# A change to a kernel

A Trainium2 kernel in raw Bass. Each change is traced through the code before it is run; then its result is given, and at the end why.

## The inputs

From the reference program:

~~~python
D_MODEL = 1024
BATCH = 1
SEQ = 512
DEPTH = 2
N_META = 16
GRID_W = 64
Q_BLOCK = 128
HEAD_DIM = 64
A_HEADS = D_MODEL // 256
A_VDIM = 2 * HEAD_DIM
B_HEADS = D_MODEL // 128
B_KV_HEADS = 2
C_HEADS = D_MODEL // 64
C_KV_HEADS = 2
WINDOW = 128
D_FF = 4 * D_MODEL
REL_BUCKETS = 32
REL_MAX_DIST = 128
REL_HEADS = A_HEADS + C_HEADS
ROPE_THETA = 10000.0
ROPE_AXIS_DIM = HEAD_DIM // 2
EPS = 1e-6
NEG_INF = -1e30
N_EVEN = (DEPTH + 1) // 2
N_ODD = DEPTH // 2
A_Q = A_HEADS * 2 * HEAD_DIM
A_K = A_HEADS * 2 * HEAD_DIM
A_V = A_HEADS * A_VDIM
B_Q = B_HEADS * HEAD_DIM
B_K = B_KV_HEADS * HEAD_DIM
B_V = B_KV_HEADS * HEAD_DIM
EVEN_SPLITS = (A_Q, A_Q + A_K, A_Q + A_K + A_V, A_Q + A_K + A_V + B_Q, A_Q + A_K + A_V + B_Q + B_K)
EVEN_IN = A_Q + A_K + A_V + B_Q + B_K + B_V
EVEN_MIX = A_HEADS * A_VDIM + B_HEADS * HEAD_DIM
C_Q = C_HEADS * HEAD_DIM
C_K = C_KV_HEADS * HEAD_DIM
ODD_SPLITS = (C_Q, C_Q + C_K)
ODD_IN = C_Q + 2 * C_K
ODD_MIX = C_HEADS * HEAD_DIM
def setup_inputs(seed=0):
    out = dict(first_inputs(seed))
    for name, value in second_inputs(seed + 1).items():
        if name != "x":
            out[name + "_2"] = value
    return out
def setup_inputs(seed=0):
    import zlib
    import numpy as np
    out = dict(_drawn_inputs(seed))
    spreads = {}
    factors = {'qk_norm': 8.0,
     'sinks': 8.0,
     'g_mix_2': 3.339,
     'a_re_2': 200.0,
     'a_im_2': 77.696,
     'log_dt_2': 95.704,
     'b_re_2': 148.32,
     'b_im_2': 155.528,
     'c_re_2': 154.752,
     'c_im_2': 137.104,
     'g_ffn_2': 3.1}
    for name, (base, spread) in spreads.items():
        noise = np.random.default_rng([zlib.crc32(name.encode()), seed]).standard_normal(out[name].shape)
        drawn = base * np.exp(spread * noise) if base else spread * noise
        out[name] = __import__('jax').numpy.asarray(drawn.astype(out[name].dtype))
    for name, factor in factors.items():
        out[name] = (out[name] * factor).astype(out[name].dtype)
    return out
~~~

## The kernel

This version passes the check below. Parts that the changes do not touch are left out, as marked.

~~~python
from contextlib import ExitStack, contextmanager
import math
import numpy as np
import concourse.bass as bass
from concourse import mybir
F32 = mybir.dt.float32
F32R = mybir.dt.float32r
I32 = mybir.dt.int32
ALU = mybir.AluOpType
ACT = mybir.ActivationFunctionType
AX_X = mybir.AxisListType.X
ds = bass.ds
P = 128
D_MODEL = 1024
SEQ = 512
N_META = 16
LEN = SEQ + N_META
HALF = LEN // 2
LEAD = 512 - HALF
DT = D_MODEL // P
EPS = 1e-6
NEG = -1e30
MLP_HALF = 16
D_FF = 4096
FFN = 2816
FFN_TILES = FFN // P
# ... lines 27 to 37 left out
RING = LAG + 1
# ... lines 39 to 50 left out
def shape_constants():
# ... lines 52 to 64 left out
    cols = np.concatenate([np.tile(np.arange(64), 8), np.zeros(N_META)]).astype(np.float32)
# ... lines 66 to 79 left out
class Tally:
    def __init__(self, eng, sems, split=False):
        self.split = split
        self.eng, self.sems, self.n, self.i, self.per = eng, sems, {}, None, {}
    def at(self, name, back=0):
        v = self.n.get(name, 0) - back
        assert v > 0, name
        if self.i is None or not self.per.get(name, 0):
            return v
        v = self.i * self.per[name] + v
        if self.split:
            v = self.eng.to_reg(v)
            self.eng.wait_ge(self.sems[name], 1)
        return v
    def due(self, name, back=0):
        return self.n.get(name, 0) > back
    def up(self, name, by=1):
        self.saw(name, by)
        return by
    def saw(self, name, by=1):
        self.n[name] = self.n.get(name, 0) + by
    @contextmanager
    def loop(self, turns, per):
        before = dict(self.n)
# ... lines 104 to 118 left out
           "hi": n, "lo": n, "unit_used": n - tiles}
# ... lines 120 to 122 left out
class Projection:
    def __init__(self, name, step, steps, body, peel=0, tail=0, order=None, **more):
        self.order = order
        self.name, self.step, self.steps, self.body, self.peel = name, step, steps, body, peel
        units = {len(t) for t in step}
        self.count = steps * sum(len(t) for t in step)
        self.turns = (steps - peel * body - tail) // body
        self.tail = steps - (peel + self.turns) * body
        self.more = {k: v * body for k, v in more.items()}
        assert len(units) == 1 or self.turns <= 1
        self.tiles, self.units = len(step) * body, units.pop()
    def run(self, T, emit):
        for n in range(self.peel):
            emit(n * self.body, self.body)
        at = self.peel * self.body
        if self.turns > 1:
            with T.loop(self.turns, per_turn(self.tiles, self.units, **self.more)) as i:
                emit(i * self.body + at, self.body)
            T.unit += (self.turns - 1) * self.tiles * self.units
            if T.has_tiles:
                T.ring[""] += (self.turns - 1) * self.tiles
        elif self.turns == 1:
            emit(at, self.body)
        at += self.turns * self.body
        for n in range(self.tail):
            emit(at + n, 1)
# ... lines 149 to 151 left out
        self.done = []
def transposed_blocks_program(nc, a, out):
# ... lines 154 to 162 left out
    w_ple_gate, w_ple_proj = kview(a["w_ple_gate_2"][0]), kview(a["w_ple_proj_2"][0])
    def mlp_up(i, half):
        return Projection(f"up{i}{half}", [[(w_up[i], half * MLP_HALF * P, 0, 8, ("hn", "hn2")[i])]], MLP_HALF, 4,
                          peel=1 if i else 4, hidden_full=1, hidden_hi=1, hidden_lo=1)
    def mlp_down(i, half):
        more = dict(h_hi=1, h_lo=1, square=1, sumsq=1) if half else {}
        if half and i:
            more = dict(h_hi=1, h_lo=1, square=1, sumsq=1, square2=1, sumsq2=1)
        k0 = half * MLP_HALF
        return Projection(f"down{i}{half}", [[(w_down[i], 0, k0, 8, ("mid", "mr")[i]),
                                               (w_down[i], 0, k0 + 8, 8, ("mid", "mr")[i])]], DT, 2,
                          peel=4 if i == half == 0 else 1, **more)
    prep = dict(h_hi=1, h_lo=1, square=1, sumsq=1)
    even_in = Projection("even_in", [[(w_in_even, 0, 0, 8, "hn")]], 17, 4, peel=4,
                         order=[12, 13, 14, 15, 16, 17, 8, 9, 10, 11, 0, 4, 1, 5, 2, 6, 3])
# ... lines 178 to 193 left out
    for m in range(DT):
        MID += [("gate_ssm", m, 0), ("glu_a", m, 0), ("glu_b", m, 0)]
        mid_step += [[(w_in_2, GATE_COL + D_MODEL + m * P, 0, 8, "hn2")],
                     [(w_glu_a, m * P, 0, 4, "y2", w_glu_b)], []]
    for m in range(0, DT, 2):
        MID += [("gate_attn", m, 0), ("gate_attn", m + 1, 0), ("attn", m, 0), ("attn", m + 1, 0)]
        mid_step += [[(w_in_2, GATE_COL + m * P, 0, 8, "hn2")], [(w_in_2, GATE_COL + (m + 1) * P, 0, 8, "hn2")],
                     [(w_attn_proj, m * P, 0, 4, "attn2", w_attn_proj[:, :, P:])], []]
    middle = Projection("middle", mid_step, 1, 1)
    SPREAD_AT = [(kind, n) for n in (5, 6) for kind in ("gate_ssm", "glu_a", "glu_b")]
    out_2 = Projection("out_2", [[(w_out_2, 0, 0, 8, "mixed")]], DT, 4, peel=1, **prep)
    ffn_in = Projection("ffn_in", [[(w_gate, 0, 0, 8, "hn2")], [(w_ffn_up, 0, 0, 8, "hn2")]], FFN_TILES, 2, peel=1,
# ... lines 206 to 221 stand in the diff
    ctx = ExitStack()
    with ctx:
        def sb(stack, name, shape, dt=F32):
            return stack.enter_context(nc.sbuf_tensor(name, shape, dt))[tuple(slice(None) for _ in shape)]
        h = sb(ctx, "h", [P, DT, LEN])
        raw = sb(ctx, "raw", [P, 4, 8, P])
# ... lines 228 to 230 left out
        ones = sb(ctx, "ones", [P, P])
        blockones = sb(ctx, "blockones", [P, P])
        gains = sb(ctx, "gains", [P, 72])
        small = sb(ctx, "small", [P, 8])
        sumsq = sb(ctx, "sumsq", [P, LEN])
        rstd = sb(ctx, "rstd", [P, LEN])
        sq = sb(ctx, "sq", [P, 2, LEN])
        stat = sb(ctx, "stat", [P, RING, 8])
# ... lines 239 to 243 left out
        eps, lam_neg, subln, eps_sq = (small[:, n:n + 1] for n in range(4))
# ... lines 245 to 247 left out
        with ExitStack() as s:
            hr_hi = sb(s, "hr_hi", [P, DT, SEQ], F32R)
            hr_lo = sb(s, "hr_lo", [P, DT, SEQ], F32R)
# ... lines 251 to 364 left out
        with ExitStack() as s:
            ffn_hi = sb(s, "ffn_hi", [P, FFN_TILES, SEQ], F32R)
            ffn_lo = sb(s, "ffn_lo", [P, FFN_TILES, SEQ], F32R)
            hid_2 = sb(s, "hid_2", [P, 2, 3, SEQ])
            p_in = sb(s, "p_in", [P, 4, 256])
            p_hi = sb(s, "p_hi", [P, 2, SEQ], F32R)
            p_lo = sb(s, "p_lo", [P, 2, SEQ], F32R)
        with ExitStack() as s:
            out_t = sb(s, "out_t", [P, DT, SEQ])
            out_sb = sb(s, "out_sb", [P, 4, D_MODEL])
        acc = [ctx.enter_context(nc.psum_tensor(f"acc{b}", [P, 2, 512], F32))[:, :, :] for b in range(2)]
        both = ctx.enter_context(nc.psum_tensor("tps", [P, 2, 512], F32))[:, :, :]
        tps = [both[:, b, :] for b in range(2)]
        ops_ = [ctx.enter_context(nc.psum_tensor(f"ops{b}", [P, 512], F32))[:, :] for b in range(2)]
# ... lines 379 to 387 left out
        sems = {n: ctx.enter_context(nc.semaphore(n)) for n in (
# ... lines 389 to 393 left out
            "t_full0", "t_full1", "t_stored0", "t_stored1",
            "o_full0", "o_full1", "o_stored0", "o_stored1",
            "sumsq", "square", "rstd", "head_square",
            "h_hi", "h_lo",
            "hidden_full", "hidden_hi", "hidden_lo",
            "gate", "gated", "mixed_hi", "mixed_lo",
            "negmax", "exp", "recip", "eps_rows", "scaled", "probs", "p_full", "p_stored", "metas",
            "dve", "act",
            "ident_in", "head_norms", "head_sums", "consts", "ends_out0", "ends_out1", "x_in", "x_rest", "meta_in", "gain_in", "vec_in", "vecs", "ssm_par", "ssm_tab", "ssm_out", "ssm_kern",
            "bias_rows", "bias_out", "bias_a_out", "bands_out", "lead_out", "bias_in", "lam", "lam_sum", "tok_root", "diag",
            "sink_key", "cleared", "rope_in", "swap_ready", "rot_in", "roped", "kswap_in", "keys_packed", "vmeta_in", "q_metas",
# ... lines 405 to 413 stand in the diff
            return buf[:, m:m + 1] if isinstance(m, int) else buf[:, ds(m, 1)]
        flat = [t.rearrange("p f n -> p (f n)") for t in acc]
        flat_t = both.rearrange("p f n -> p (f n)")
        acc1 = [t[:, LEAD:LEAD + LEN] for t in flat]
        acc2 = [t[:, 0, :] for t in acc]
        def real(t):
            return t[:, 0:SEQ]
        SRC = {"hn": (hn_hi, hn_lo, LEN), "mix": None, "mid": (mid_hi, mid_lo, LEN), "hn2": (hr_hi, hr_lo, SEQ), "hq": (hn_hi, hn_lo, SEQ), "mr": (mr_hi, mr_lo, SEQ),
               "attn2": (att_hi, att_lo, SEQ), "y2": (y_hi, y_lo, SEQ), "mixed": (mixed_hi, mixed_lo, SEQ),
               "ffn": (ffn_hi, ffn_lo, SEQ), "p": (p_hi, p_lo, SEQ)}
# ... lines 424 to 486 left out
        A_METAS.sums, A_METAS.squares = dens[:, 0:2, 4, 0], dens[:, 3, 4, 0:1]
        A_METAS.bias = [bias_m[:]] * 2
# ... lines 489 to 493 left out
        A_METAS.part = lambda x: x.rearrange("p (h m) -> p h m", m=32)[:, :, 0:N_META]
# ... lines 495 to 519 left out
        B_METAS.bias = [zeros[:]] * 2
# ... lines 521 to 523 left out
        B_METAS.part = lambda x: x.rearrange("p (v c) -> p v c", v=2)[:, :, 0:32].rearrange(
            "p v (j m) -> p v j m", j=2)
# ... lines 526 to 535 left out
        C_PAIRS, WINDOWS, at = [], [], 0
        for t in range(4):
            lo, hi = max(t - 1, 0), min(t + 2, 4)
            WINDOWS.append((at, lo * P, (hi - lo) * P))
            at += LEAD_2 + (hi - lo) * P
        for i in range(8):
            for t in range(4):
                p = Pair()
                c0, p.nq = q_cols(t)
                lo, hi = max(t - 1, 0), min(t + 2, 4)
# ... lines 546 to 567 left out
        def start(eng):
            T = Tally(eng, sems, split=eng is nc.scalar or eng is nc.sync)
# ... lines 570 to 572 left out
        def take(T, kind):
            b = T.ring[kind] % 2
            T.ring[kind] += 1
            return b
        def result(T, kind=""):
            b = take(T, kind)
            T.saw(f"{kind}full{b}")
            return b
        def others(T, kind=""):
            b = take(T, kind)
            T.saw(f"{kind}full{b}")
            T.saw(f"{kind}stored{b}")
            return b
        @block.sync
        def _(sp):
            T = start(sp)
            def load(dst, src, name):
                sp.dma_start(dst, src).then_inc(sems[name], T.up(name, 16))
            def load_x(half):
                c = slice(512 * half, 512 * half + 512)
                for t in range(4):
                    load(xin[:, t, c], a["x"][0, t * P:(t + 1) * P, c], ("x_in", "x_rest")[half])
            load_x(0)
            def units(pj, hooks={}, between={}):
                def emit(m0, n):
                    for at in range(n):
                        at = m0 + at
                        m = pj.order[at] if pj.order else at
                        for t, tl in enumerate(pj.step):
                            for w, c0, k0, kt, _, *more in tl:
                                slot = T.unit % 4
                                if T.due("lo", 3):
# ... lines 605 to 612 stand in the diff
                                between[t]()
                        if isinstance(at, int) and at in hooks:
                            hooks[at]()
                pj.run(T, emit)
            def setup_loads():
                load(onehot[:], a["c_onehot"], "consts")
                load(table[:], a["rel_table"], "consts")
                load(band_row[:], a["c_band"].to_broadcast((20, 512)), "consts")
                load(blockones[:], a["c_block"], "consts")
                load(rope[:], a["c_rope"], "rope_in")
                load(lamv[:].rearrange("p a b -> p (a b)"),
# ... lines 624 to 696 left out
            def mask_load():
                load(masks[:], a["c_masks"], "tab_in")
                load(sel[:], a["c_sel"], "tab_in")
            def ends_load(ri):
# ... lines 701 to 704 left out
                load(ends_w[:, ri].rearrange("p a b -> p (a b)"), ends_d[ri], "tab_in")
            units(middle, between={5: position_load, 6: mask_load, 7: lambda: ends_load(0), 8: lambda: ends_load(1)})
            units(out_2)
            def load_p():
                T.saw("rstd")
                sp.wait_ge(sems["rstd"], T.at("rstd"))
# ... lines 711 to 719 stand in the diff
        @block.gpsimd
        def _(pool):
            T = start(pool)
            def low(slot, part):
                T.saw("hi")
                pool.wait_ge(sems["hi"], T.at("hi"))
                nc.gpsimd.tensor_tensor(w_lo[:, part], raw[:, slot], w_hi[:, part].bitcast(F32),
                                              ALU.subtract).then_inc(sems["lo"], T.up("lo"))
# ... lines 728 to 738 left out
            def normalise(pairs, place):
                for s, p in enumerate(pairs, place):
                    for a, _ in p.carried(ops_[0]):
# ... lines 742 to 744 left out
                        nc.gpsimd.tensor_scalar(a.dest, a.dest, a.squares, None, ALU.mult).then_inc(
# ... lines 746 to 760 left out
        def _(pe):
            T = start(pe)
            mm = nc.tensor.matmul
            def open_(kind=""):
                b = take(T, kind)
                if T.due(f"{kind}stored{b}"):
                    pe.wait_ge(sems[f"{kind}stored{b}"], T.at(f"{kind}stored{b}"))
                return b
            def close(ins, b, kind=""):
                ins.then_inc(sems[f"{kind}full{b}"], T.up(f"{kind}full{b}"))
                T.saw(f"{kind}stored{b}")
            def next_weights():
                part = T.unit % 2
                T.saw("lo")
                pe.wait_ge(sems["lo"], T.at("lo"))
                T.unit += 1
                return part
            def three(out, part, k, x_hi, x_lo, first, last):
                mm(out, w_hi[:, part, k, :], x_hi, start=first, stop=False)
                mm(out, w_hi[:, part, k, :], x_lo, start=False, stop=False)
                return mm(out, w_lo[:, part, k, :], x_hi, start=False, stop=last)
# ... lines 782 to 815 left out
            def unit(b, kt, k0, src, first, last, ready=None, again=False, ahead=None, begun=None):
# ... lines 817 to 827 left out
                    pe.wait_ge(sems["lo"], T.at("lo"))
# ... lines 829 to 844 left out
            def project(pj, source=None, ready=None, after_first=None, after={}, after_tile=None, ahead=(), begun=None):
                if ready:
                    T.saw(*ready)
                at_first, ahead = [ready, after_first, begun], list(ahead)
                def emit(m0, n):
                    for m in range(n):
                        for t, tl in enumerate(pj.step):
                            b = at_first[2].b if at_first[2] else open_()
                            k = 0
                            if not tl:
                                _, _, _, kt, src, _ = before[0]
                                close(unit(b, kt, 0, SRC[src], True, True, again=True), b)
                            before = tl
                            for u, (w, c0, k0, kt, src, *_) in enumerate(tl):
                                last = u == len(tl) - 1
                                ins = unit(b, kt, k, source or SRC[src], u == 0, last, at_first[0],
                                           ahead=ahead.pop(0) if ahead else None, begun=at_first[2])
                                k += kt
                                if last:
                                    close(ins, b)
                                else:
                                    ins.then_inc(sems["unit_used"], T.up("unit_used"))
                            if at_first[1]:
                                at_first[1]()
                            at_first[:] = None, None, None
                            if after_tile:
                                after_tile(t)
                        if isinstance(m0, int) and m0 + m in after:
                            after[m0 + m]()
                pj.run(T, emit)
# ... lines 875 to 883 left out
                pe.wait_ge(sems["sumsq"], T.at("sumsq"))
# ... lines 885 to 887 left out
            def transposes(kind, pairs):
                b = open_(kind)
                for out, x, k in pairs:
                    t = (tps if kind == "t_" else ops_)[b]
                    ins = nc.tensor.transpose(out(t), x, ident[k:k + x.shape[0], k:k + x.shape[0]])
                close(ins, b, kind)
            def attend(pairs, metaT, fill, drain):
# ... lines 895 to 920 left out
                def turn(s):
# ... lines 922 to 931 left out
                    unit = ident[0:p.nq, 0:p.nq]
# ... lines 933 to 945 left out
                def values(s):
                    p = pairs[s]
                    pe.wait_ge(sems["p_stored"], copied_0 + s + 1)
                    b, last = p.b, len(p.tiles[0])
                    def weights(o, k):
                        return probsT_1[:, s % 2, o, k, :] if k < last else metaT[:, s % 2, 0 if p.joint else o, :]
                    if p.differ:
                        for k in range(last + 1):
                            for rows, v in p.v:
                                ins = mm(ops_[b][rows, 0:v[k].shape[1]], weights(1, k)[:, rows], v[k],
                                         start=k == 0, stop=k == last)
                    else:
                        for sums in (p.sums_of[n:n + 2] for n in range(0, len(p.sums_of), 2)):
                            for k in range(last + 1):
                                for o, rows, queries, to in sums:
                                    ins = mm(ops_[b][rows, to], p.v[o][k], weights(o, k)[:, queries],
                                             start=k == 0, stop=k == last)
                    close(ins, b, "o_")
# ... lines 964 to 1058 left out
            H_LO = ("h_lo", DT)
# ... lines 1060 to 1239 left out
            def both_stats():
                T.saw("sumsq", DT + 1)
                pe.wait_ge(sems["sumsq"], T.at("sumsq"))
# ... lines 1243 to 1248 left out
                close(mm(ops_[b][:], ones[:], real(sumsq), start=True, stop=True), b, "o_")
            project(middle, None, H_LO, both_stats, after_tile=middle_after)
            project(out_2, None, ("mixed_lo", DT))
            project(ffn_in, None, H_LO, second_stats)
            T.saw("p_in", 16)
            pe.wait_ge(sems["p_in"], T.at("p_in"))
            for c in range(2):
                transposes("t_", [(lambda t, q=q: t[:, q * P:(q + 1) * P], p_in[:, q, c * P:(c + 1) * P], 0)
                                  for q in range(4)])
            project(ffn_down, None, ("hidden_lo", FFN_TILES))
            T.saw("p_split", 2)
# ... lines 1260 to 1287 stand in the diff
            fn = nc.scalar.activation
            def wait_last():
                kind = f"full{(T.ring[''] - 1) % 2}"
                if T.due(kind):
                    act.wait_ge(sems[kind], T.at(kind))
            early, left_over = [], []
            def next_hi(within):
                if early:
                    early.clear()
                    return
                n = T.unit + 1
                if n == N_UNITS:
                    return
                T.saw(f"raw{n % 4}", 16 * loads[n])
                act.wait_ge(sems[f"raw{n % 4}"], T.at(f"raw{n % 4}"))
                if within:
                    act.wait_ge(sems["unit_used"], T.at("unit_used"))
                else:
                    wait_last()
                fn(w_hi[:, n % 2], raw[:, n % 4], ACT.Copy).then_inc(sems["hi"], T.up("hi"))
            def project(pj, duty=None, own=(), first=None, second=None, carry=False):
# ... lines 1309 to 1342 left out
            def stored(b):
                act.wait_ge(sems[f"stored{b}"], T.at(f"stored{b}"))
            def all_stored(kind=""):
                for b in range(2):
                    act.wait_ge(sems[f"{kind}stored{b}"], T.at(f"{kind}stored{b}"))
            def squares(m, n, second, fresh=None):
                v = real if second else (lambda t: t)
                if T.due("sumsq", 1):
                    act.wait_ge(sems["sumsq"], T.at("sumsq", 1))
                fn(v(sq[:, n % 2, :]), v(tile(h, m)), ACT.Square).then_inc(sems["square"], T.up("square"))
                T.saw("sumsq")
            def norm_tile(m, n, g0, second):
                v = real if second else (lambda t: t)
                fn(tile(hr_hi if second else hn_hi, m), v(tile(h, m)), ACT.Copy, scale=col(gains, m + g0)).then_inc(
                    sems["h_hi"], T.up("h_hi"))
                squares(m, n, second)
            def root_of(b, out, in_, count):
                act.wait_ge(sems[f"full{b}"], T.at(f"full{b}"))
                fn(out, in_, ACT.Sqrt, bias=eps, scale=1.0 / count).then_inc(sems[f"stored{b}"], T.up(f"stored{b}"))
# ... lines 1362 to 1385 left out
            def dma(dst, src, name):
                act.dma_start(dst, src).then_inc(sems[name], T.up(name, 16))
# ... lines 1388 to 1396 left out
            def attend(pairs, metaT):
                n, last_square, ring_0 = len(pairs), None, T.ring["o_"]
# ... lines 1399 to 1417 left out
                    fn(metaT[0:rows, s % 2, which, 0:p.nq], meta, ACT.Copy).then_inc(sems["metas"], T.up("metas"))
                    for a, x in p.carried(ops_[b]):
                        fn(a.mixed[0], a.part(x), ACT.Copy, scale=subln).then_inc(sems["metas"], T.up("metas"))
# ... lines 1421 to 1427 left out
                for s in range(n + LAG):
# ... lines 1429 to 1434 left out
                    if s >= LAG + 2 and pairs[s - LAG - 2].differ:
                        squares_of(s - LAG - 2)
                        if not pairs[s - LAG - 1].differ:
                            last_square = s
# ... lines 1439 to 1474 left out
            fn(small[:, 6:7], eps, ACT.Sqrt).then_inc(sems["metas"], T.up("metas"))
# ... lines 1476 to 1479 left out
            fn(w_hi[:, 0], raw[:, 0], ACT.Copy).then_inc(sems["hi"], T.up("hi"))
# ... lines 1481 to 1510 left out
            def even_duty(m, s, t, b):
# ... lines 1512 to 1515 left out
                if 1 <= m <= 5:
# ... lines 1517 to 1520 left out
                    for c, w in ((0, HALF), (HALF, HALF)):
                        o = result(T, "o_")
                        act.wait_ge(sems[f"o_full{o}"], T.at(f"o_full{o}"))
                        fn(root_e[:, x % 2, c:c + w], ops_[o][:, 0:w], ACT.Sqrt, bias=eps,
                           scale=1.0 / 64).then_inc(sems[f"o_stored{o}"], T.up(f"o_stored{o}"))
# ... lines 1526 to 1638 left out
                    fn(small[:, 6:7], small[:, 6:7], ACT.Exp, scale=0.0).then_inc(sems["metas"], T.up("metas"))
# ... lines 1640 to 1741 left out
            def middle_tile(m, s, t, b):
# ... lines 1743 to 1777 left out
                G = gtmp[:, n % 2]
                if kind in ("gate_ssm", "gate_attn"):
                    stored(b)
                    fn(G[:, 0, :], G[:, 0, :], ACT.Sigmoid).then_inc(sems["gate"], T.up("gate"))
# ... lines 1782 to 1802 left out
                if kind == "glu_b":
                    act.wait_ge(sems[f"full{b}"], T.at(f"full{b}"))
                    if n >= 2:
                        act.wait_ge(sems["gated"], T.at("gated", 1))
                    fn(G[:, 1, :], acc2[b], ACT.Sigmoid).then_inc(sems[f"stored{b}"], T.up(f"stored{b}"))
# ... lines 1808 to 1817 left out
                if kind == "attn":
                    T.saw("gated")
                    act.wait_ge(sems["gated"], T.at("gated"))
                    fn(mixed_hi[:, n, :], G[:, 0, :], ACT.Copy).then_inc(sems["mixed_hi"], T.up("mixed_hi"))
            project(middle, middle_tile, own=[t for t, x in enumerate(MID) if x[0] == "glu_b"], first=both_stats)
            residual(out_2, 48, True)
            def ffn(m, s, t, b):
                G = hid_2[:, s % 2]
                if t == 0:
                    stored(b)
                    fn(G[:, 1, :], G[:, 0, :], ACT.Sigmoid).then_inc(sems["gate"], T.up("gate"))
                else:
                    T.saw("hidden_full", 2)
                    act.wait_ge(sems["hidden_full"], T.at("hidden_full"))
                    fn(tile(ffn_hi, m), G[:, 2, :], ACT.Copy).then_inc(sems["hidden_hi"], T.up("hidden_hi"))
            def round_p():
                for c in range(2):
                    b = result(T, "t_")
                    act.wait_ge(sems[f"t_full{b}"], T.at(f"t_full{b}"))
                    fn(p_hi[:, c, :], tps[b][:], ACT.Copy).then_inc(sems["p_split"], T.up("p_split"))
                    T.saw(f"t_stored{b}")
            project(ffn_in, ffn, first=second_stats, carry=True)
            left_over.append(round_p)
            def down(m, s, t, b):
                stored(b)
# ... lines 1843 to 1878 stand in the diff
            T = start(dve)
            v = nc.vector
            def step(ins):
                ins.then_inc(sems["dve"], T.up("dve"))
                dve.wait_ge(sems["dve"], T.at("dve"))
            def project(pj, duty=None, own=()):
                def emit(m0, n):
                    for s in range(n):
                        for t, tl in enumerate(pj.step):
                            for u in range(len(tl)):
                                T.saw("hi")
                                T.saw("lo")
                                if u:
                                    T.saw("unit_used")
                            b = take(T, "")
                            T.saw(f"full{b}")
                            if t in own:
                                T.saw(f"stored{b}")
                            duty(m0 + s, s, t, b)
                pj.run(T, emit)
            def store(ins, b):
                ins.then_inc(sems[f"stored{b}"], T.up(f"stored{b}"))
# ... lines 1901 to 1910 left out
            def add_square(n, second):
                r = real if second else (lambda t: t)
                T.saw("square")
                dve.wait_ge(sems["square"], T.at("square"))
                dve.wait_ge(sems["sumsq"], T.at("sumsq"))
                v.tensor_tensor(r(sumsq), r(sumsq), r(sq[:, n % 2, :]), ALU.add).then_inc(
                    sems["sumsq"], T.up("sumsq"))
            def clear_sum():
                v.memset(sumsq[:], 0.0).then_inc(sems["sumsq"], T.up("sumsq"))
            def stats(second):
                for _ in range(1 if second else 2):
                    b = others(T, "o_")
                    dve.wait_ge(sems[f"o_stored{b}"], T.at(f"o_stored{b}"))
                r = real(rstd) if second else rstd[:]
                v.reciprocal(r, r).then_inc(sems["rstd"], T.up("rstd"))
                dve.wait_ge(sems["rstd"], T.at("rstd"))
            def by_rstd(dst):
                def duty(m, s, t, b):
                    dve.wait_ge(sems[f"full{b}"], T.at(f"full{b}"))
                    store(v.tensor_tensor(tile(dst, m), acc1[b], rstd[:], ALU.mult), b)
                return duty
            def odd_queries(m, s, t, b):
                dve.wait_ge(sems[f"full{b}"], T.at(f"full{b}"))
# ... lines 1934 to 1940 left out
            def odd_keys(m, s, t, b):
                dve.wait_ge(sems[f"full{b}"], T.at(f"full{b}"))
                to = qkv_o[:, DT + 1, :] if m else k_o[:, 0:LEN]
                store(v.tensor_tensor(to, acc1[b], rstd[:], ALU.mult), b)
            def residual(pj, g0, second, twice=False):
# ... lines 1946 to 1949 left out
                def duty(m, s, t, b):
                    dve.wait_ge(sems[f"full{b}"], T.at(f"full{b}"))
                    if second:
                        hm = real(tile(h, m))
                        store(v.tensor_tensor(hm, hm, acc2[b], ALU.add), b)
                    else:
                        hm = tile(h, m)
# ... lines 1957 to 1965 left out
            def attend(pairs, last_unit):
# ... lines 1967 to 1995 left out
                def outputs(s):
# ... lines 1997 to 2003 left out
                    else:
                        hi, lo = p.dest
# ... lines 2006 to 2095 left out
                dve.wait_ge(sems["t_stored0"], T.at("t_stored0"))
                dve.wait_ge(sems["t_stored1"], T.at("t_stored1"))
# ... lines 2098 to 2182 left out
                dve.wait_ge(sems["t_stored0"], T.at("t_stored0"))
                dve.wait_ge(sems["t_stored1"], T.at("t_stored1"))
# ... lines 2185 to 2606 left out
                dve.wait_ge(sems["t_stored0"], T.at("t_stored0"))
                dve.wait_ge(sems["t_stored1"], T.at("t_stored1"))
# ... lines 2609 to 2649 left out
            def middle_tile(m, s, t, b):
                kind, n, x = MID[t]
                G = gtmp[:, n % 2]
# ... lines 2653 to 2705 left out
                    dve.wait_ge(sems["gate"], T.at("gate"))
# ... lines 2707 to 2720 left out
                if kind == "glu_b":
                    dve.wait_ge(sems[f"stored{b}"], T.at(f"stored{b}"))
                    dve.wait_ge(sems[f"stored{1 - b}"], T.at(f"stored{1 - b}"))
                    v.tensor_tensor(mix_ssm[:, n, :], G[:, 0, :], G[:, 1, :], ALU.mult).then_inc(
                        sems["gated"], T.up("gated"))
# ... lines 2726 to 2735 left out
                if kind == "attn":
                    dve.wait_ge(sems["dve"], T.at("dve"))
                    dve.wait_ge(sems[f"stored{b}"], T.at(f"stored{b}"))
                    v.tensor_tensor(G[:, 0, :], G[:, 0, :], mix_ssm[:, n, :], ALU.add).then_inc(
                        sems["gated"], T.up("gated"))
# ... lines 2741 to 2747 left out
            def ffn(m, s, t, b):
                G = hid_2[:, s % 2]
                dve.wait_ge(sems[f"full{b}"], T.at(f"full{b}"))
                store(v.tensor_tensor(G[:, 2 * t, :], acc2[b], real(rstd), ALU.mult), b)
                if t:
                    T.saw("gate")
                    dve.wait_ge(sems["gate"], T.at("gate"))
                    v.tensor_tensor(G[:, 1, :], G[:, 1, :], G[:, 0, :], ALU.mult).then_inc(
                        sems["hidden_full"], T.up("hidden_full"))
                    dve.wait_ge(sems["hidden_full"], T.at("hidden_full"))
                    dve.wait_ge(sems[f"stored{b}"], T.at(f"stored{b}"))
                    v.tensor_tensor(G[:, 2, :], G[:, 2, :], G[:, 1, :], ALU.mult).then_inc(
# ... lines 2760 to 2762 left out
                    v.tensor_tensor(tile(ffn_lo, m), G[:, 2, :], tile(ffn_hi, m).bitcast(F32), ALU.subtract).then_inc(
                        sems["hidden_lo"], T.up("hidden_lo"))
            project(ffn_in, ffn)
            for c in range(2):
                b = result(T, "t_")
                dve.wait_ge(sems[f"t_full{b}"], T.at(f"t_full{b}"))
                T.saw("p_split")
                dve.wait_ge(sems["p_split"], T.at("p_split"))
                v.tensor_tensor(p_lo[:, c, :], tps[b][:], p_hi[:, c, :].bitcast(F32), ALU.subtract).then_inc(
                    sems[f"t_stored{b}"], T.up(f"t_stored{b}"))
            def down(m, s, t, b):
                dve.wait_ge(sems[f"full{b}"], T.at(f"full{b}"))
                hm = real(tile(h, m))
                store(v.tensor_tensor(hm, hm, acc2[b], ALU.add), b)
                T.saw("h_hi")
                dve.wait_ge(sems["h_hi"], T.at("h_hi"))
                v.tensor_tensor(tile(hr_lo, m), hm, tile(hr_hi, m).bitcast(F32), ALU.subtract).then_inc(
                    sems["h_lo"], T.up("h_lo"))
            project(ffn_down, down)
            clear_sum()
            def keep_result(k):
                b = result(T, "t_")
# ... lines 2785 to 2820 stand in the diff
    nc = bacc.Bacc("TRN2", target_bir_lowering=False, num_devices=1)
    arrays, aps = {}, {}
    for name, x in list(inputs.items()) + list(shape_constants().items()):
        x = np.ascontiguousarray(x)
        arrays[f"in_{name}"] = x
        aps[name] = nc.dram_tensor(f"in_{name}", x.shape, mybir.dt.from_np(x.dtype), kind="ExternalInput").ap()
    out = nc.dram_tensor("out_0", (1, SEQ, D_MODEL), F32, kind="ExternalOutput").ap()
# ... lines 2828 to 2830 left out
~~~

## The check

Each version is built for the chip and then run in the instruction-level simulator with its race detector on. The run must end, and the outputs must be finite and agree with the reference within bounds. A version can fail by a data race, a semaphore race, a deadlock, NaN or inf, wrong values, a read of memory that it has not written, or a refusal by the build. The simulator fills memory that was never written with NaN and refuses most reads of bytes that still belong to an earlier tile.

## Change 1, to the kernel above

~~~diff
--- before.py
+++ after.py
@@ -206,16 +206,18 @@
                         gate=1, hidden_full=2, hidden_hi=1, hidden_lo=1)
     ffn_down = Projection("ffn_down", [[(w_ffn_down, 0, 0, 8, "ffn"), (w_ffn_down, 0, 8, 8, "ffn"),
                                         (w_ffn_down, 0, 16, 6, "ffn")]], DT, 4, peel=1, h_hi=1, h_lo=1)
-    ple = Projection("ple", [[(w_ple_gate, 0, 0, 8, "hn2")], [(w_ple_gate, P, 0, 8, "hn2")],
-                             [(w_ple_proj, 0, 0, 2, "p", w_ple_proj[:, :, P:])], []], DT // 2, DT // 2, peel=1,
-                     order=list(range(0, DT, 2)))
+    ple_values = [Projection(f"ple_values{x}", [[(w_ple_proj, 0, 0, 2, "p", *(w_ple_proj[:, :, n * P:] for n in (1, 2, 3)))]],
+                             1, 1, order=[4 * x]) for x in range(2)]
+    ple_gates = [Projection("ple_gates0", [[(w_ple_gate, 0, 0, 8, "hn2")]], 4, 4, order=[0, 1, 2, 3]),
+                 Projection("ple_gates1", [[(w_ple_gate, 0, 0, 8, "hn2")]], 3, 3, order=[4, 5, 6])]
+    ple_last = Projection("ple_last", [[(w_ple_gate, 0, 0, 8, "hn2")]], 1, 1, order=[7])
     order = [even_in, even_last, even_out]
     for half in range(2):
         order += [mlp_up(0, half), mlp_down(0, half)]
     order += [odd_kv, odd_q, odd_last, odd_out]
     for half in range(2):
         order += [mlp_up(1, half), mlp_down(1, half)]
-    order += [middle, out_2, ffn_in, ffn_down, ple]
+    order += [middle, out_2, ffn_in, ffn_down, ple_values[0], ple_gates[0], ple_values[1], ple_gates[1], ple_last]
     by_name = {x.name: x for x in order}
     N_UNITS = sum(x.count for x in order)
     loads = [len(u) - 4 for x in order for _ in range(x.steps) for t in x.step for u in t]
@@ -405,9 +407,14 @@
             "mixer_ready", "h_scaled", "pos_in", "tab_in", "u_ready", "u_out", "u_in", "state_in", "scanned",
             "y_gated", "y_ready", "y_split", "square2", "sumsq2", "attended", "weights", "share_hi", "share_lo", "sel_round", "p_in", "p_split",
             "s_full0", "s_full1", "s_stored", "combined", "group_exp",
-            "result", "result_last", "rstd_tok", "out_act", "out_dve", "done")}
+            "values", "result", "result_last", "gate_full", "last_square", "rstd_tok", "out_act", "out_part", "out_dve", "done")}
         block = ctx.enter_context(nc.Block())
         rstd_tok = stat[:, 0, 0:4]
+        no_sums = stat[:, 1, 0:2]
+        LATE = (DT - 1) * P
+        values_2 = hid_2.rearrange("p a b n -> p (a b) n")
+        def token_half(n):
+            return slice(SEQ // 2 * n, SEQ // 2 * n + SEQ // 2)
         def tile(buf, m):
             return buf[:, m, :] if isinstance(m, int) else buf[:, ds(m, 1), :].rearrange("p a n -> p (a n)")
         def col(buf, m):
@@ -605,8 +612,8 @@
                                     sp.wait_ge(sems["lo"], T.at("lo", 3))
                                 cols = slice(m * P + c0, m * P + c0 + P) if isinstance(m, int) else ds(m * P + c0, P)
                                 load(raw[:, slot, 0:kt, :], w[:, k0:k0 + kt, cols], f"raw{slot}")
-                                for w2 in more:
-                                    load(raw[:, slot, kt:2 * kt, :], w2[:, k0:k0 + kt, cols], f"raw{slot}")
+                                for n2, w2 in enumerate(more, 1):
+                                    load(raw[:, slot, n2 * kt:n2 * kt + kt, :], w2[:, k0:k0 + kt, cols], f"raw{slot}")
                                 T.saw("lo")
                                 T.unit += 1
                             if t in between:
@@ -711,9 +718,12 @@
                 load(p_in[:], a["p_2"][0, 0].rearrange("(t p) c -> p t c", p=P), "p_in")
             units(ffn_in, {1: load_p})
             units(ffn_down)
-            units(ple)
+            for x in range(2):
+                units(ple_values[x])
+                units(ple_gates[x])
+            units(ple_last)
             assert T.unit == N_UNITS
-            for q in (1, 3):
+            for q in (0, 1, 3):
                 T.saw("out_dve")
                 sp.wait_ge(sems["out_dve"], T.at("out_dve"))
                 load(out[q * P:(q + 1) * P, :], out_sb[:, q, :], "done")
@@ -1260,28 +1270,65 @@
             pe.wait_ge(sems["p_split"], T.at("p_split"))
             for kind in ("t_stored0", "t_stored1"):
                 pe.wait_ge(sems[kind], T.at(kind))
-            steps = []
+            def values(x):
+                part = next_weights()
+                for n in range(4):
+                    b = open_() if n % 2 == 0 else b
+                    for k in range(2):
+                        ins = three(acc[b][:, n % 2, :], part, 2 * n + k, p_hi[:, k, :], p_lo[:, k, :], k == 0, k == 1)
+                    if n % 2:
+                        close(ins, b)
             def turn_result(k):
-                kind = "result" if k < DT - 2 else "result_last"
-                T.saw(kind)
-                pe.wait_ge(sems[kind], T.at(kind))
+                T.saw("result")
+                pe.wait_ge(sems["result"], T.at("result"))
                 transposes("t_", [(lambda t, q=q: t[:, q * P:(q + 1) * P],
                                    out_t[:, k, q * P:(q + 1) * P], 0) for q in range(4)])
-            def ple_tile(t):
-                if t == 1:
-                    if steps:
-                        turn_result(2 * len(steps) - 2)
-                        turn_result(2 * len(steps) - 1)
-                    steps.append(t)
-            project(ple, None, H_LO, after_tile=ple_tile)
-            turn_result(DT - 2)
-            turn_result(DT - 1)
-            T.saw("sumsq", DT + 1)
-            pe.wait_ge(sems["sumsq"], T.at("sumsq"))
-            b = open_("o_")
-            for q in range(4):
-                ins = mm(ops_[b][:, q:q + 1], sumsq[:, q * P:(q + 1) * P], ones[:, 0:1], start=True, stop=True)
-            close(ins, b, "o_")
+            def gate(k):
+                part, b = next_weights(), open_()
+                for j in range(DT):
+                    if j == 2 and k > 1:
+                        turn_result(k - 2)
+                    ins = three(acc[b][:, 0, :], part, j, hr_hi[:, j, :], hr_lo[:, j, :], j == 0, j == DT - 1)
+                close(ins, b)
+            def last_tokens(n):
+                T.saw("last_square")
+                if n == 0:
+                    T.saw("sumsq", DT)
+                    pe.wait_ge(sems["sumsq"], T.at("sumsq"))
+                b = open_("o_")
+                mm(ops_[b][:, 0:2], ones[:], no_sums, start=True, stop=False)
+                for x in (sumsq, sq[:, 1, :]):
+                    if x is not sumsq:
+                        pe.wait_ge(sems["last_square"], T.at("last_square"))
+                    for q in range(2):
+                        at = (2 * n + q) * P
+                        ins = mm(ops_[b][:, q:q + 1], x[:, at:at + P], ones[:, 0:1], start=False,
+                                 stop=x is not sumsq and q == 1)
+                close(ins, b, "o_")
+                T.saw("result_last")
+                pe.wait_ge(sems["result_last"], T.at("result_last"))
+                transposes("t_", [(lambda t, q=q: t[:, q * P:(q + 1) * P],
+                                   out_t[:, DT - 1, (2 * n + q) * P:(2 * n + q + 1) * P], 0) for q in range(2)])
+            values(0)
+            project(ple_gates[0], None, H_LO)
+            for k in (1, 2, 3):
+                gate(k)
+            values(1)
+            for k in (4, 5, 6):
+                gate(k)
+            part, b = next_weights(), open_()
+            for n in range(2):
+                for j in range(DT):
+                    if (n, j) == (0, 2):
+                        turn_result(DT - 3)
+                    if (n, j) == (1, 3):
+                        turn_result(DT - 2)
+                    if (n, j) == (1, 6):
+                        last_tokens(0)
+                    ins = three(acc[b][:, n, 0:SEQ // 2], part, j, hr_hi[:, j, token_half(n)], hr_lo[:, j, token_half(n)],
+                                j == 0, j == DT - 1)
+                ins.then_inc(sems["gate_full"], T.up("gate_full"))
+            last_tokens(1)
         @block.scalar
         def _(act):
             T = start(act)
@@ -1843,36 +1890,48 @@
                 fn(tile(hr_hi, m), real(tile(h, m)), ACT.Copy).then_inc(sems["h_hi"], T.up("h_hi"))
             project(ffn_down, down)
             T.saw("sumsq")
-            def embed(m, s, t, b):
-                if t < 2:
+            def keep_values():
+                next_hi(False)
+                T.unit += 1
+                for n in range(2):
+                    b = take(T, "")
+                    T.saw(f"full{b}")
                     act.wait_ge(sems[f"full{b}"], T.at(f"full{b}"))
-                    if T.due("gated", 2):
-                        act.wait_ge(sems["gated"], T.at("gated", 2))
-                    fn(hid_2[:, s % 2, t, :], acc2[b], ACT.Sigmoid).then_inc(
-                        sems[f"stored{b}"], T.up(f"stored{b}"))
-                else:
-                    T.saw("gated")
-                    act.wait_ge(sems["gated"], T.at("gated"))
-                    k = 2 * m + t - 2
-                    if k == DT - 2:
-                        fn(small[:, 6:7], eps, ACT.Sqrt).then_inc(sems["metas"], T.up("metas"))
-                    squares(k, t, True)
-                    if k < DT - 2:
-                        fn(out_t[:, k, :], real(h[:, k, :]), ACT.Copy, scale=gains[:, 56 + k:57 + k]).then_inc(
-                            sems["result"], T.up("result"))
-            project(ple, embed, own=(0, 1))
-            b = result(T, "o_")
-            act.wait_ge(sems[f"o_full{b}"], T.at(f"o_full{b}"))
-            fn(rstd_tok, ops_[b][:, 0:4], ACT.Sqrt, bias=eps, scale=1.0 / D_MODEL).then_inc(
-                sems[f"o_stored{b}"], T.up(f"o_stored{b}"))
-            T.saw("rstd_tok")
+                    if T.due("gated"):
+                        act.wait_ge(sems["gated"], T.at("gated"))
+                    fn(values_2[:, 2 * n:2 * n + 2, :], acc[b], ACT.Copy).then_inc(sems[f"stored{b}"], T.up(f"stored{b}"))
+            def embed(k, b):
+                act.wait_ge(sems[f"full{b}"], T.at(f"full{b}"))
+                fn(values_2[:, 4 + k % 2, :], acc2[b], ACT.Sigmoid).then_inc(sems[f"stored{b}"], T.up(f"stored{b}"))
+                T.saw("gated")
+                act.wait_ge(sems["gated"], T.at("gated"))
+                squares(k, k, True)
+                fn(out_t[:, k, :], real(h[:, k, :]), ACT.Copy, scale=gains[:, 56 + k:57 + k]).then_inc(
+                    sems["result"], T.up("result"))
+            for x in range(2):
+                keep_values()
+                project(ple_gates[x], lambda m, s, t, b, x=x: embed(m + 4 * x, b), own=(0,))
+            T.unit += 1
+            b = take(T, "")
+            for n in range(2):
+                T.saw("gate_full")
+                act.wait_ge(sems["gate_full"], T.at("gate_full"))
+                fn(values_2[:, 5, token_half(n)], acc[b][:, n, 0:SEQ // 2], ACT.Sigmoid).then_inc(
+                    sems["gate"], T.up("gate"))
+                fn(small[:, 6:7], eps, ACT.Sqrt).then_inc(sems["metas"], T.up("metas"))
+                o = result(T, "o_")
+                act.wait_ge(sems[f"o_full{o}"], T.at(f"o_full{o}"))
+                fn(rstd_tok[:, 2 * n:2 * n + 2], ops_[o][:, 0:2], ACT.Sqrt, bias=eps, scale=1.0 / D_MODEL).then_inc(
+                    sems[f"o_stored{o}"], T.up(f"o_stored{o}"))
+            T.saw("rstd_tok", 2)
             act.wait_ge(sems["rstd_tok"], T.at("rstd_tok"))
-            for q in (0, 2):
-                fn(out_sb[:, q, :], out_sb[:, q, :], ACT.Copy, scale=rstd_tok[:, q:q + 1]).then_inc(
-                    sems["out_act"], T.up("out_act"))
-                act.wait_ge(sems["out_act"], T.at("out_act"))
-                dma(out[q * P:(q + 1) * P, :], out_sb[:, q, :], "done")
-            T.saw("done", 32)
+            done = out_sb[:, 2, 0:LATE]
+            fn(done, done, ACT.Copy, scale=rstd_tok[:, 2:3]).then_inc(sems["out_act"], T.up("out_act"))
+            act.wait_ge(sems["out_act"], T.at("out_act"))
+            T.saw("out_part", 3)
+            act.wait_ge(sems["out_part"], T.at("out_part"))
+            dma(out[2 * P:3 * P, :], out_sb[:, 2, :], "done")
+            T.saw("done", 48)
             act.wait_ge(sems["done"], T.at("done"))
         @block.vector
         def _(dve):
@@ -2785,36 +2844,55 @@
                 dve.wait_ge(sems[f"t_full{b}"], T.at(f"t_full{b}"))
                 v.tensor_copy(out_sb[:, :, k * P:(k + 1) * P], tps[b].rearrange("p (q c) -> p q c", q=4)).then_inc(
                     sems[f"t_stored{b}"], T.up(f"t_stored{b}"))
-            def embed(m, s, t, b):
-                if t == 2 and m:
-                    keep_result(2 * m - 2)
-                    keep_result(2 * m - 1)
-                if t >= 2:
-                    G = hid_2[:, s % 2, t - 2, :]
-                    dve.wait_ge(sems[f"stored{b}"], T.at(f"stored{b}"))
-                    dve.wait_ge(sems[f"full{b}"], T.at(f"full{b}"))
-                    store(v.tensor_tensor(G, acc2[b], G, ALU.mult), b)
-                    dve.wait_ge(sems[f"stored{b}"], T.at(f"stored{b}"))
-                    hm = real(tile(h, 2 * m + t - 2))
-                    v.tensor_tensor(hm, hm, G, ALU.add).then_inc(sems["gated"], T.up("gated"))
-                    k = 2 * m + t - 2
-                    if k >= DT - 2:
-                        dve.wait_ge(sems["gated"], T.at("gated"))
-                        v.tensor_scalar(out_t[:, k, :], hm, gains[:, 56 + k:57 + k], None, ALU.mult).then_inc(
-                            sems["result_last"], T.up("result_last"))
-                    add_square(t, True)
-            project(ple, embed, own=(0, 1))
-            keep_result(DT - 2)
-            keep_result(DT - 1)
-            b = others(T, "o_")
-            dve.wait_ge(sems[f"o_stored{b}"], T.at(f"o_stored{b}"))
-            v.reciprocal(rstd_tok, rstd_tok).then_inc(sems["rstd_tok"], T.up("rstd_tok"))
-            dve.wait_ge(sems["rstd_tok"], T.at("rstd_tok"))
-            for kind in ("t_stored0", "t_stored1"):
-                dve.wait_ge(sems[kind], T.at(kind))
-            for q in (1, 3):
-                v.tensor_scalar(out_sb[:, q, :], out_sb[:, q, :], rstd_tok[:, q:q + 1], None, ALU.mult).then_inc(
-                    sems["out_dve"], T.up("out_dve"))
+            v.memset(no_sums, 0.0).then_inc(sems["dve"], T.up("dve"))
+            def values_kept():
+                T.saw("hi")
+                T.saw("lo")
+                for _ in range(2):
+                    b = take(T, "")
+                    T.saw(f"full{b}")
+                    T.saw(f"stored{b}")
+            def embed(k, b):
+                if k > 1:
+                    keep_result(k - 2)
+                G, hm = values_2[:, k % 4, :], real(h[:, k, :])
+                dve.wait_ge(sems[f"stored{b}"], T.at(f"stored{b}"))
+                step(v.tensor_tensor(G, G, values_2[:, 4 + k % 2, :], ALU.mult))
+                v.tensor_tensor(hm, hm, G, ALU.add).then_inc(sems["gated"], T.up("gated"))
+                add_square(k, True)
+            for x in range(2):
+                values_kept()
+                project(ple_gates[x], lambda m, s, t, b, x=x: embed(m + 4 * x, b), own=(0,))
+            keep_result(DT - 3)
+            for n in range(2):
+                c = token_half(n)
+                G, hm = values_2[:, 3, c], h[:, DT - 1, c]
+                T.saw("gate")
+                dve.wait_ge(sems["gate"], T.at("gate"))
+                step(v.tensor_tensor(G, G, values_2[:, 5, c], ALU.mult))
+                step(v.tensor_tensor(hm, hm, G, ALU.add))
+                v.tensor_tensor(sq[:, 1, c], hm, hm, ALU.mult).then_inc(sems["last_square"], T.up("last_square"))
+                v.tensor_scalar(out_t[:, DT - 1, c], hm, gains[:, 55 + DT:56 + DT], None, ALU.mult).then_inc(
+                    sems["result_last"], T.up("result_last"))
+                if n == 0:
+                    keep_result(DT - 2)
+                    kept = (T.ring["t_"] - 1) % 2
+                b, o = result(T, "t_"), others(T, "o_")
+                dve.wait_ge(sems[f"o_stored{o}"], T.at(f"o_stored{o}"))
+                own = rstd_tok[:, 2 * n:2 * n + 2]
+                v.reciprocal(own, own).then_inc(sems["rstd_tok"], T.up("rstd_tok"))
+                dve.wait_ge(sems["rstd_tok"], T.at("rstd_tok"))
+                dve.wait_ge(sems[f"t_full{b}"], T.at(f"t_full{b}"))
+                if n == 0:
+                    dve.wait_ge(sems[f"t_stored{kept}"], T.at(f"t_stored{kept}"))
+                for q in range(2):
+                    at = 2 * n + q
+                    v.tensor_scalar(out_sb[:, at, LATE:], tps[b][:, q * P:(q + 1) * P], rstd_tok[:, at:at + 1], None,
+                                    ALU.mult).then_inc(sems["out_part"], T.up("out_part"))
+                    if at != 2:
+                        done = out_sb[:, at, 0:LATE]
+                        v.tensor_scalar(done, done, rstd_tok[:, at:at + 1], None, ALU.mult).then_inc(
+                            sems["out_dve"], T.up("out_dve"))
 def kernel(**inputs):
     import concourse.bacc as bacc
     from concourse.bass_utils import run_bass_kernel_spmd
~~~

### Trace

1. The diff in order.
   - `ple` is replaced by `ple_values[0..1]`, `ple_gates[0..1]` and `ple_last`. This changes `order`, `N_UNITS` and `loads`.
   - Semaphores `values`, `gate_full`, `last_square` and `out_part` are added, with `no_sums` (`stat[:, 1, 0:2]`), `LATE`, `values_2` (six rows over `hid_2`) and `token_half`.
   - The SP load of extra weights now goes to `n2 * kt`. SP issues the units in the new order and stores q = 0, 1, 3.
   - PE gets `values`, `gate`, `last_tokens`, `project(ple_gates[0], None, H_LO)`, loops over gates and a split last tile. It touches acc, tps and ops_.
   - ACT gets `keep_values`, `embed(k, b)`, halved last sigmoid and root, and one output block (q = 2).
   - DVE gets a memset of `no_sums`, `values_kept`, `embed(k, b)`, a halved last tile and split output scaling.

2. Unit counts come from `self.count = steps * sum(len(t) for t in step)`. `ple_values0` gives 1, `ple_gates0` gives 4, `ple_values1` gives 1, `ple_gates1` gives 3, and `ple_last` gives 1, for a total of 10. SP runs `units(ple_values[x])`, `units(ple_gates[x])` and `units(ple_last)`, which loads 10, and `assert T.unit == N_UNITS` holds. Call these units U0 (values 0), U1..U4 (gates 0-3), U5 (values 1), U6..U8 (gates 4-6) and U9 (gate 7).

3. Weight loads for U0. The tuple has 8 entries, so `len(u) - 4` is 4 loads and 64 increments. With kt = 2 the destinations are rows 0:2, 2:4, 4:6 and 6:8 of the 8 rows of `raw`. The columns are m*128 plus n*128, with m = 0 and m = 4, so they reach 1024 at most. PE reads `2 * n + k`, rows 0..7. Sizes and contents agree.

4. How many tiles does each engine take from `ple_gates[0]`? The object has steps 4, body 4, peel 0 and tail 0, so `self.turns = (4 - 0 - 0) // 4 = 1` and `run` calls `emit(0, 4)`. On ACT, `project(ple_gates[x], lambda ...)` gives embed k = 0, 1, 2, 3 for x = 0 and k = 4, 5, 6 for x = 1. DVE does the same. Both consume U1..U4 and U6..U8.

5. Does PE consume the same number? Its code is `values(0)`, `project(ple_gates[0], None, H_LO)`, `for k in (1, 2, 3): gate(k)`, `values(1)`, three gates, then the last tile. PE's `project` has `def emit(m0, n): for m in range(n): for t, tl in enumerate(pj.step):` with `b = open_()` and `unit(...)` inside, then `pj.run(T, emit)`. With n = 4 this is four tiles, U1 through U4, not one. After it `gate(1)` calls `next_weights()`, which takes the next unit, U5. The PE total is 1 + 4 + 3 + 1 + 3 + 1 = 13 units against 10 supplied. Nothing printed cuts `emit` to one tile. The hidden body of `unit` handles a single unit, since `project` calls it once for each entry of `tl`.

6. Does the surplus produce wrong numbers or a stop first? Follow the results. PE's `project` has no `after_tile` here, so no `turn_result` is issued during U1..U4. `turn_result(k - 2)` is only reached inside `gate(k)` for k > 1, hence first in `gate(2)`, after `gate(1)`.
   - DVE embed(0): waits `stored{b}`, multiplies, adds into h, increments `gated`, then adds the square. It has no `keep_result` and proceeds.
   - DVE embed(1): the same.
   - DVE embed(2): `if k > 1: keep_result(k - 2)` comes first. `keep_result(0)` does `dve.wait_ge(sems[f"t_full{b}"], ...)` for a new t_ result, which only PE's `transposes("t_", ...)` raises through `close`. DVE stops here until PE reaches `turn_result(0)`.
   - ACT embed(2): writes the sigmoid, raises `stored{b}`, then runs `T.saw("gated")` and `act.wait_ge(sems["gated"], ...)`. The third `gated` increment of this section comes from DVE embed(2), after `keep_result(0)`. ACT stops here.

7. Can PE get to `turn_result(0)` anyway? PE needs U5's `lo` for `gate(1)` and U6's for `gate(2)`. Pool makes `lo` after `hi` (`pool.wait_ge(sems["hi"], ...)`), and ACT makes `hi` in `next_hi`, which handles `n = T.unit + 1`, one unit ahead. While ACT handles U3 (gate 2), the furthest `hi` it can have issued is U4's. U5's `hi` is issued when ACT handles U4, after embed(2) returns. The lines of ACT's `project` are left out, and `early` and `carry` could move one conversion. Even if U5 were available, `gate(2)` would need U6 before its j == 2 transpose, and w_hi has only two parts. So PE waits on `lo`, ACT on `gated`, and DVE on `t_full`, while PE holds the only transpose that would free DVE. The cycle is closed by `if j == 2 and k > 1: turn_result(k - 2)`, which sits behind `next_weights()`.

8. Could the acc ring stop PE sooner? U3 opens the bank of U1, whose `stored` is raised by ACT embed(0), and U4 opens that of U2, raised by embed(1). Both are met, so PE runs through U4 and the stop is at `gate(1)`.

9. Is there a data race before that point? In `keep_values` ACT writes `values_2` rows 0-1 and 2-3. Their readers in `ffn` are behind many DVE `stored` increments that ACT's `down` has waited on. Rows 4 and 5 alternate: the write for k = 2 follows the wait on `gated` of embed(1), which DVE raises after its `step` has completed the k = 0 multiply. DVE reads row k after waiting `stored{b}`, and embed(0) and embed(1) cover both banks' earlier copies. The acc copies in `keep_values` follow `full{b}`, raised on the last matmul of each pair. The Trainium skill states that matmuls complete in program order, so both banks have landed. No race is met here.

10. `squares(k, k, True)` waits `sumsq` back by one, so sq[k % 2] is free after add_square(k-2). `clear_sum` plus seven adds is 8 = DT, matching `T.saw("sumsq", DT)`.

11. The `no_sums` memset increments `dve`. The next `step` waits for the full `dve` count, and PE later waits `sumsq`, so the zeros are ordered before the matmul. On the trn2 rule for has_written, the first `start=True` write covers columns 0:2, and the `start=False` writes then add to them. That part is sound.

12. Later pieces. `sq[:, 1, c]` is rewritten by DVE after add_square(6) has waited for add_square(5). The DVE multiply reads h twice from SBUF at the same partitions, which is legal. SP stores q = 0, 1, 3 after `out_dve`, ACT stores q = 2 after `out_act` and three `out_part`, and `done` reaches 48 + 16. These are never reached.

13. Weighing. The decisive fault is the four-tile projection on PE followed by gates 1-3 again. It does not depend on the schedule: DVE's third embed needs a transpose that PE issues only after units that ACT cannot convert until DVE moves. Even without that cycle, PE would ask for `lo` counts beyond the units that exist. No race or refusal is seen before it, so the forecast is a deadlock.

Verdict before the run: it deadlocks (chance of passing: 3 in 100).

### Result

The version deadlocked.

~~~text
DeadlockException: Deadlock detected!
simulate(): machine quiescent with 9 timeline(s) still parked — deadlock:
  Core 0: DVE waits for PE, PE waits for PL, PL waits for ACT, ACT waits for DVE.
  The program has branches, so an instruction said to be still to come may never run.
  Core 0: DVE is stuck at I-18189 (TensorCopy, kernel.py:2845): t_full0 (Sem111) is 40 and must be >= 41. PE I-12275 (Matmult, kernel.py:902) would add 1, but comes 11 instructions after I-12263, where PE is stuck; 4 more instructions would add to it.
  Core 0: PE is stuck at I-12263 (EventSemaphore, just before kernel.py:789): lo (Sem105) is 322 and must be >= 323. PL I-1130 (TensorTensor, kernel.py:736) adds 1 on each pass of its loop, and PL is stuck in that loop at I-1138; 5 more instructions would add to it.
  Core 0: PL is stuck at I-1138 (TensorTensor, kernel.py:736): hi (Sem104) is 322 and must be >= 323. ACT I-15117 (Activation, kernel.py:1354) would add 1, but comes 8 instructions after I-15106, where ACT is stuck; 3 more instructions would add to it.
  Core 0: ACT is stuck at I-15106 (EventSemaphore, just before kernel.py:1399): gated (Sem129) is 18 and must be >= 19. DVE I-18193 (TensorTensor, kernel.py:2861) would add 1, but comes 2 instructions after I-18189, where DVE is stuck; 4 more instructions would add to it.
  Core 0: SP is stuck at I-931 (DMACop
~~~

## Trying a fix

Step 5 found it. The four-tile projection makes `gate(1)` eat the second values unit; PE's wait for `lo` 323 is `gate(2)`'s, 11 instructions before the transpose due to raise `t_full0` to 41. PE must project gate 0 alone, keeping `H_LO` and the interleaved transposes.

~~~diff
--- before.py
+++ after.py
@@ -1311,5 +1311,5 @@
                                    out_t[:, DT - 1, (2 * n + q) * P:(2 * n + q + 1) * P], 0) for q in range(2)])
             values(0)
-            project(ple_gates[0], None, H_LO)
+            project(Projection("ple_first", ple_gates[0].step, 1, 1), None, H_LO)
             for k in (1, 2, 3):
                 gate(k)
~~~

PE now takes 1 + 1 + 3 + 1 + 3 + 1 = 10 units, as loaded, and `gate(2)` uses the third gate's unit, already converted when ACT reaches the third `embed`. The new projection stays outside `order`, so no count changes. The seven `result` waits match seven increments. The risk is in the tail that the deadlock hid: zero-started sums, split halves and output blocks ordered by later increments of one engine. The recount finds no fault there, so a pass is likely. Chance of passing: 83 in 100.

The patched version failed with a data race.

~~~text
RaceCondition: Single-core race (core 0)
WRITE(small) without proper synchronization with prior op WRITE(small) which is Activation instruction #1196, but this WRITE is only synchronized with Activation instructions through #1195.
Prior Instruction I-15075 : ACT Activation out=[dt.float32@small_set+6:[[8, 128], [1, 1]]] in=[dt.float32@small_set:[[8, 128], [1, 1]], 0, 1, 0] func=ActivationFunctionType.Sqrt  update:S[metas]++1
Current Instruction I-15080 : ACT Activation out=[dt.float32@small_set+6:[[8, 128], [1, 1]]] in=[dt.float32@small_set:[[8, 128], [1, 1]], 0, 1, 0] func=ActivationFunctionType.Sqrt  update:S[metas]++1
~~~

### A second try, on top of the first

The first fault is gone: no deadlock is reported, and the run now shows a race that it hid. I-15075 and I-15080 are both ACT `Sqrt` activations into `small[:, 6:7]`. They are the table warm-ups of n = 0 and n = 1 in the halved tail that the change put into a loop. Between them ACT waits for `gate_full` and perhaps others, but no wait implies that its own operation #1196, the first warm-up, has ended; the message allows only through #1195. One repair is to supply a completion that comes after it. DVE's first `rstd_tok` increment does: it follows `o_stored` from ACT's root, which follows the warm-up on ACT. Moving the existing `rstd_tok` wait into the loop orders the second warm-up and needs no count of `metas`. No other printed scratch write repeats so.

~~~diff
--- before.py
+++ after.py
@@ -1924,6 +1924,6 @@
                 fn(rstd_tok[:, 2 * n:2 * n + 2], ops_[o][:, 0:2], ACT.Sqrt, bias=eps, scale=1.0 / D_MODEL).then_inc(
                     sems[f"o_stored{o}"], T.up(f"o_stored{o}"))
-            T.saw("rstd_tok", 2)
-            act.wait_ge(sems["rstd_tok"], T.at("rstd_tok"))
+                T.saw("rstd_tok")
+                act.wait_ge(sems["rstd_tok"], T.at("rstd_tok"))
             done = out_sb[:, 2, 0:LATE]
             fn(done, done, ACT.Copy, scale=rstd_tok[:, 2:3]).then_inc(sems["out_act"], T.up("out_act"))
~~~

ACT waits for `rstd_tok` 1 and then 2. DVE's first reciprocal needs `keep_result(DT - 2)`, whose transposes PE issues before the second `gate_full`, and ACT's first root, issued before the new wait. No cycle arises. The second increment needs ACT's second root, so it cannot overtake the first wait. What remains is a fault later in the tail, such as the shared output rows; the recount orders those through `rstd_tok`, `out_part` and `out_dve`. Chance of passing: 82 in 100.

The patched version passed the check.

The pass confirms that a one-tile PE projection ends the deadlock and that the wait moved into the loop ends the race; the patched version was not run on a chip. No part of the change is given up. The wait orders more than the race needs, since ACT's second-half sigmoid now also waits for DVE's first reciprocal. Placed between that sigmoid and the second `Sqrt` into `small[:, 6:7]`, it would still order the two writes and would not hold the sigmoid back; this was not run. Both `Sqrt`s write the same value, computed from `eps`, and no line printed after them reads that column, so the wait meets the check's rule; nothing printed shows that the outputs depended on it. The first try's "finds no fault there" was false: the repeated warm-up raced.

## Why change 1 failed

Every engine must take the same units in the same order, whether through a projection or by hand, and a transpose that another engine awaits must not sit behind units that engine has yet to release. Before the change, PE ran `ple` through one `project` call, with all but the last two of its transposes in `after_tile`. The same semaphore waits would hang a chip (not run), as the Trainium skill's page on debugging hangs describes for unsatisfiable waits.

The race has its own rule, which comes from the check: two activations on ACT that write the same bytes need a wait or an explicit drain that covers the first one's completion. The old `embed` issued its `Sqrt` into `small[:, 6:7]` only for `k == DT - 2`; the new loop issues it for both halves.

The trace in hindsight. Steps 5 and 6 decided it and hold. Step 8 is false in "the stop is at `gate(1)`": `gate(1)` had passed. The stuck wait is only 11 instructions before the transpose awaited on `t_full0`, which fits the start of `gate(2)`; `gate(1)` alone would add 24 matmuls. Step 7 is false in "U5's `hi` is issued when ACT handles U4, after embed(2) returns": four `hi` increments were still to come, U6 to U9, so U5's was already issued. The same count makes false its sentence that while ACT handles U3 "the furthest `hi` it can have issued is U4's". That step rested on ACT's left-out `project` lines, and its fallback, that `gate(2)` needs U6, is what happened. Step 12 walked the tail but missed the repeated `Sqrt` into one column, which the deadlock hid until the first try. The patched version's pass agrees with the soundness findings of steps 9 to 11.

To carry over. When a projection helper is mixed with hand-written steps, expand `emit(m0, n)` on each engine and compare units taken with units loaded; then check whether a transpose another engine awaits sits behind the surplus units. When a tail is put into a loop, check each repeated write, scratch included, for a wait that implies that the previous turn's write has ended.
